# Hybrid block: RWKV mixing, sparse attention and gated convolutional FFN

A Trainium2 kernel in Tile, and a series of changes to it. Each change is traced through the code, then its result is given.

The kernel normalises 512 tokens of width 1024, splits activations and weights into a high and a low F32R part, and forms each dense projection as three matmul passes that accumulate in one PSUM bank. `wnext` streams weights through `raw`, `whi` and `wlo` slots in the order in which `weight_tiles` yields them. A loop over four head pairs prepares the RWKV vectors and Gram blocks, a chunk loop carries the recurrent state, and compressed, selected and window attention follow, then the gated projections and the FFN. PSUM is shared out as four `mm`, two `a` and two `b` banks. Tile derives waits and slot releases from the accesses, and `tc.manual_schedule` sections hold the named engines to code order.

## The kernel

This version passes the check below. Parts that the changes do not touch are left out, as marked.

~~~python
import math
from contextlib import ExitStack
import numpy as np
import concourse.bass as bass
import concourse.tile as tile
from concourse import mybir
from concourse._compat import with_exitstack
F32 = mybir.dt.float32
F32R = mybir.dt.float32r
I32 = mybir.dt.int32
AF = mybir.ActivationFunctionType
ALU = mybir.AluOpType
AX = mybir.AxisListType
PSUM = bass.MemoryType.PSUM
DRAM = bass.MemoryType.DRAM
S = 512
D = 1024
NT = S // 128
KT = D // 128
DH = 64
H = 8
NH2 = H // 2
C = 64
NCH = S // C
DFF = 2816
NF = DFF // 128
NCMP = 31
NEG = -1e30
NGA = 1
NGB = 7
DECAY = math.exp(-0.5)
O_Q, O_KC, O_VC, O_KS, O_VS, O_KW, O_VW, O_GATE, O_RWKV, O_GA, O_GB = (
    0, 512, 640, 768, 896, 1024, 1152, 1280, 1304, 3096, 4120)
W_SW = O_RWKV - O_KS
ROWS = {}
# ... lines 36 to 41 left out
NROWS = _n
NR0 = ROWS["ffn_norm_g"][0]
DBG = {}
def consts_array():
    p = np.arange(128)
    q = np.arange(128)
    ident = np.eye(128)
    s, t = p[:, None] % C, q[None, :] % C
    mask = np.where(q[None, :] < C, s < t, s <= t)
    ones = (p[:, None] // DH) == (q[None, :] // DH)
    cmask = p[:, None] >= np.arange(32)[None, :] * 16 + 31
    return np.concatenate([ident, mask, ones, cmask], axis=1).astype(np.float32)
def onehot_array():
    def bucket(n):
        m = np.maximum(n, 1).astype(np.float32)
        ratio = np.log(m / np.float32(16)) / np.float32(math.log(8.0))
        large = np.minimum(16 + (ratio * np.float32(16)).astype(np.int32), 31)
        return np.where(n < 16, n, large)
    dist = 255 - np.arange(384)
    oh = np.zeros((33, dist.size), np.float32)
    ok = dist >= 0
    oh[bucket(np.maximum(dist, 0)), np.arange(dist.size)] = ok
    oh[32] = ~ok
    return oh
@with_exitstack
def hybrid_block(ctx: ExitStack, tc: tile.TileContext, A: dict, out: bass.AP):
    nc = tc.nc
    v, sc, te = nc.vector, nc.scalar, nc.tensor
    NWARM = 22
    def dbg(name, ap):
        if name in DBG:
            nc.sync.dma_start(DBG[name], ap)
    x_in = A["x"][0]
    w_in = A["w_in"][0]
    cp = ctx.enter_context(tc.tile_pool(name="const", bufs=1))
    ps = ctx.enter_context(tc.tile_pool(name="psum", bufs=1, space=PSUM))
    hp = ctx.enter_context(tc.tile_pool(name="hT", bufs=1))
    dp = ctx.enter_context(tc.tile_pool(name="dram", bufs=1, space=DRAM))
    wp = ctx.enter_context(tc.tile_pool(name="w", bufs=1))
    def pool(name, side="left"):
        cm = tc.tile_pool(name=name, bufs=1, side=side)
        return cm, cm.__enter__()
    def close(cm):
        cm.__exit__(None, None, None)
    def bank(tag, bufs, shape=(128, 512)):
        return ps.tile(list(shape), F32, name="ps_" + tag, tag=tag, bufs=bufs)
    def mmb():
        return bank("mm", 4)
    def pa():
        return bank("a", 2)
    def pb():
        return bank("b", 2)
    def mm(o, l, r, start, stop):
        te.matmul(o, lhsT=l, rhs=r, start=start, stop=stop)
    def act(o, i, f=AF.Copy, **kw):
        sc.activation(o, i, f, **kw)
    def tt(o, a, b, op):
        v.tensor_tensor(o, a, b, op=op)
    def ts(o, a, s1, s2, op0=ALU.mult, op1=ALU.add):
        if s2 is None:
            v.tensor_scalar(o, a, s1, None, op0=op0)
        else:
            v.tensor_scalar(o, a, s1, s2, op0=op0, op1=op1)
    def stt(o, a, s, b, op0=ALU.mult, op1=ALU.add):
        v.scalar_tensor_tensor(o, a, s, b, op0=op0, op1=op1)
    kc = cp.tile([128, 416], F32, name="kc")
    ident, mask, ones, cmask = kc[:, 0:128], kc[:, 128:256], kc[:, 256:384], kc[:, 384:416]
    prm = cp.tile([128, NROWS], F32, name="prm")
    cw = cp.tile([128, 4, 2 * NF], F32, name="cw")
    xp_cm, xp = pool("x")
    xt = xp.tile([128, NT, D], F32, name="xt")
    eps1 = xp.tile([128, 1], F32, name="eps1")
    v.memset(eps1, 1e-6)
    one = xp.tile([128, 1], F32, name="one")
    v.memset(one, 1.0)
    act(one, one, AF.Sqrt)
    pr0 = xp.tile([8, 128], F32, name="pr0")
    for t in range(NT):
        nc.sync.dma_start(xt[:, t], x_in[128 * t:128 * t + 128])
    sc.dma_start(ident, A["consts"][:, 0:128])
    sc.dma_start(pr0, A["attn_norm_g"][0].rearrange("(r p) -> r p", p=128))
    pra = xp.tile([NR0, 128], F32, name="pra")
    for name in ("rwkv_mu", "rwkv_w0", "rwkv_a0", "rwkv_k_k", "rwkv_k_a", "rwkv_r_k", "rwkv_ln_g", "rwkv_ln_b"):
        r0, n = ROWS[name]
        src = A[name]
        if name == "rwkv_r_k":
            src = src.rearrange("l h d -> l (h d)")
        nc.gpsimd.dma_start(pra[r0:r0 + n], src[0].rearrange("(r p) -> r p", p=128))
    nc.gpsimd.dma_start(kc[:, 128:416], A["consts"][:, 128:416])
    ang = cp.tile([128, 8], F32, name="ang")
    pt = pa()
    te.transpose(pt[:, 0:8], pr0, ident[0:8, 0:8])
    v.tensor_copy(ang, pt[:, 0:8])
    def col(name, i=0):
        r0, n = ROWS[name]
        return prm[:, r0 + i:r0 + i + 1]
    def cols(name):
        r0, n = ROWS[name]
        return prm[:, r0:r0 + n]
    def rstd(ap, n, eps=1e-6, tag=""):
        p, w = ap.shape
        m, y = (cp.tile([128, 32], F32, name=k, tag=k + tag, bufs=2)[0:p, 0:w] for k in ("rs_m", "rs_y"))
        ts(m, ap, 1.0 / n, eps)
        ts(ap.bitcast(I32), m.bitcast(I32), -0.5, float(0x5f3759df))
        for i in range(3):
            tt(y, ap, ap, ALU.mult)
            stt(y, y, -0.5, m, ALU.mult, ALU.mult)
            stt(ap, y, 1.5, ap, ALU.add, ALU.mult)
    def square_sums(ss, h, xt, t, hf):
        cs = slice(512 * hf, 512 * hf + 512)
        act(h[:, cs], xt[:, t, cs], AF.Square, accum_out=ss[:, t, hf:hf + 1])
    def pair_transposes(gcols, hh, hl, hs, pair):
        cs = slice(256 * pair, 256 * pair + 256)
        pts = [pa(), pa(), pb(), pb()]
        def part(k):
            return pts[k % 4][:, 256 * (k // 4):256 * (k // 4) + 256]
        for j in range(4):
            for k in (j, j + 4):
                for i in range(2):
                    te.transpose(part(k)[:, 128 * i:128 * i + 128], hs[2 * pair + i][:, 128 * k:128 * k + 128], ident)
        for k in range(KT):
            act(hh[:, k, cs], part(k), AF.Copy, scale=gcols[:, k:k + 1])
            stt(hl[:, k, cs], part(k), gcols[:, k:k + 1], hh[:, k, cs].bitcast(F32), ALU.mult, ALU.subtract)
    def norm_tiles(pool_):
        return (cp.tile([128, NT, 2], F32, name="ss", tag="ss"),
                [pool_.tile([128, D], F32, name="h", tag="h", bufs=NT) for _ in range(NT)])
    hh = hp.tile([128, KT, S], F32R, name="hh", tag="hh")
    hl = hp.tile([128, KT, S], F32R, name="hl", tag="hl")
    def weight_tiles():
        def cols(w, o, kt=KT, eng=v):
            return w[:, o:o + 128], kt, 128, eng
        def rows(w, o, n, kt=KT, eng=v):
            step = 1024 // n
            for i, k0 in enumerate(range(0, kt, step)):
                kn = min(step, kt - k0)
                yield w[128 * k0:128 * (k0 + kn), o:o + n], kn, n, eng[i] if type(eng) is list else eng
        pool_ = nc.gpsimd
        yield cols(w_in, O_RWKV + 1536, eng=pool_)
        yield cols(w_in, O_RWKV + 1664, eng=pool_)
        for p in range(NH2):
            for o in (512, 0, 1024):
                yield cols(w_in, O_RWKV + o + 128 * p)
        yield cols(w_in, O_KC)
        yield from rows(w_in, O_Q, 512, eng=[v, pool_, ("spare", pool_), v])
        yield cols(w_in, O_VC)
        yield from rows(w_in, O_KS, 256, eng=[v, ("spare", v)])
        for m in range(NGA):
            yield cols(w_in, O_GA + 128 * m)
        yield from rows(w_in, O_KW, 280, eng=pool_)
        for m in range(NGA, KT):
            if m < 4:
                for s4 in range(m if m > NGA else 0, m + 1):
                    for s_ in "kv":
                        yield A["cmp_w1_" + s_][0][512 * s4:512 * s4 + 512], 4, 256, None
            yield cols(w_in, O_GA + 128 * m)
        for m in range(NGB):
            yield cols(w_in, O_GB + 128 * m)
        for m in range(KT):
            if m + NGB < KT:
                yield cols(w_in, O_GB + 128 * (m + NGB), eng=pool_ if m else v)
            yield cols(A["w_proj_b"][0], 128 * m, NH2, eng=pool_)
        for m in range(KT):
            yield cols(A["w_proj_a"][0], 128 * m, NH2)
        yield from rows(A["w_out"][0], 0, 512)
        yield from rows(A["w_out"][0], 512, 512, eng=())
        for f in range(NF):
            yield cols(A["w_up"][0], DFF + 128 * f)
            yield cols(A["w_up"][0], 128 * f)
        for hf in range(2):
            yield from rows(A["w_down"][0], 512 * hf, 512, NF)
    wtiles = weight_tiles()
    loads, ahead, late = [], [], []
    def wload():
        nxt = next(wtiles, None)
        if nxt is not None:
            src, kt, n, eng = nxt
            raw = wp.tile([128, kt, n], F32, name="raw", tag="raw", bufs=3)
            nc.sync.dma_start(raw, src.rearrange("(k p) n -> p k n", p=128))
            loads.append((raw, kt, n, eng))
    def wsplit():
        if loads and urgent and loads[0][3] != ():
            with tc.high_priority():
                wsplit_()
        else:
            wsplit_()
    urgent = []
    def wsplit_():
        if loads:
# ... lines 230 to 237 left out
            else:
                hi = wp.tile([128, kt, n], F32R, name="whi", tag="whi", bufs=2)
# ... lines 240 to 243 left out
                lo = wp.tile([128, kt, n], F32R, name="wlo", tag="wlo", bufs=2)
            eng.tensor_tensor(lo, raw, hi.bitcast(F32), op=ALU.subtract)
            ahead.append((hi, lo))
    def wnext(kt, n):
        wload()
        if loads and loads[0][3] != ():
            wsplit()
        w = ahead.pop(0)
        assert list((w if type(w) is not tuple else w[0]).shape) == [128, kt, n]
        return w
    _, hs = norm_tiles(xp)
    ssx = xp.tile([128, NT], F32, name="ssx")
# ... lines 256 to 258 left out
    def rstd2(r):
        m, y, z = (xp.tile([128, 2], F32, name=k, tag=k, bufs=2) for k in ("rx_m", "rx_y", "rx_z"))
        act(y, r, AF.Sqrt, scale=1.0 / D, bias=eps1)
        ts(m, r, 1.0 / D, 1e-6)
        v.reciprocal(y, y)
        tt(z, y, y, ALU.mult)
        stt(z, z, -0.5, m, ALU.mult, ALU.mult)
        stt(r, z, 1.5, y, ALU.add, ALU.mult)
    def scaled(eng, t, c0=0, n=D):
        o, i, r = hs[t][:, c0:c0 + n], xt[:, t, c0:c0 + n], ssx[:, t:t + 1]
        if eng is sc:
            act(o, i, AF.Copy, scale=r)
        else:
            ts(o, i, r, None)
    with tc.manual_schedule(engines={getattr(mybir.EngineType, e) for e in ("PE", "Activation", "DVE", "Pool")}):
# ... lines 274 to 282 left out
        def turn(t, k):
            te.transpose(pts[k][:, 128 * t:128 * t + 128], hs[t][:, 128 * k:128 * k + 128], ident)
# ... lines 285 to 289 left out
        hi = wp.tile([128, KT, 128], F32R, name="whi", tag="whi", bufs=2)
        lo = wp.tile([128, KT, 128], F32R, name="wlo", tag="wlo", bufs=2)
# ... lines 292 to 319 left out
    omm = cp.tile([128, 14], F32, name="omm")
    ts(omm, cols("rwkv_mu"), -1.0, 1.0)
    w0h = cp.tile([128, 4], F32, name="w0h")
    ts(w0h, cols("rwkv_w0"), 0.5, None)
    kah = cp.tile([128, 4], F32, name="kah")
    ts(kah, cols("rwkv_k_a"), 0.5, None)
    a0h = cp.tile([128, 4], F32, name="a0h")
    ts(a0h, cols("rwkv_a0"), 0.5, None)
    oma = cp.tile([128, 4], F32, name="oma")
# ... lines 329 to 332 left out
    def run(g):
        while True:
            try:
                next(g)
            except StopIteration as e:
                return e.value
    def dense_fm_g(xh, xl, kt=KT):
        hi, lo = wnext(kt, 128)
        p = mmb()
        for k in range(kt):
            mm(p, hi[:, k], xh[:, k], k == 0, False)
            mm(p, hi[:, k], xl[:, k], False, False)
            if 4 * k == 3 * kt - 4:
                yield
        for k in range(kt):
            mm(p, lo[:, k], xh[:, k], False, k == kt - 1)
        return p
    def dense_fm(xh, xl, kt=KT):
        return run(dense_fm_g(xh, xl, kt))
    gp_cm, gp = pool("tb", "right")
# ... lines 353 to 356 left out
    AR = mp.tile([128, NH2, NCH, 2, C], F32, name="AR", tag="AR")
    AB = abp.tile([128, NCH, NH2, 2, 128], F32, name="AB")
    BKT = rp.tile([128, NCH, NH2, 2, DH], F32, name="BKT")
    UV = rp.tile([128, NCH, NH2, 2, DH], F32, name="UV")
    BO = gp.tile([128, 4, S], F32, name="BO", tag="BO")
    PC = rp.tile([128, NH2, NCH], F32, name="PC")
    sg = gp.tile([128, S], F32, name="sg", tag="sg")
    g2 = gp.tile([128, 512], F32, name="g2", tag="g2")
    scanm = tp.tile([128, NCH, C], F32, name="scanm")
    v.memset(scanm, 1.0)
    v.memset(scanm[:, :, 0:1], 0.0)
    wa = tp.tile([128, 512], F32, name="wa")
    nc.gpsimd.dma_start(wa[0:64], A["rwkv_w2"][0])
    nc.gpsimd.dma_start(wa[64:128], A["rwkv_a2"][0])
    nc.gpsimd.dma_start(g2, A["rwkv_g2"][0])
    def shift_mix(p, m, dst):
        mu = col("rwkv_mu", m)
        act(dst, p, AF.Copy, scale=omm[:, m:m + 1])
        stt(dst[:, 1:], p[:, :-1], mu, dst[:, 1:])
    def t2(name, bufs=1):
        return tp.tile([128, S], F32, name=name, tag=name, bufs=bufs)
# ... lines 378 to 383 left out
    prb = tp.tile([NROWS - NR0, 128], F32, name="prb")
    for name, (r0, n) in ROWS.items():
        if r0 >= NR0:
# ... lines 387 to 393 left out
            else:
                nc.gpsimd.dma_start(prb[r0:r0 + n], src[0].rearrange("(r p) -> r p", p=128))
    cr = tp.tile([88, 2, 128], F32, name="cr")
    nc.gpsimd.dma_start(cr[0:44, 0], A["conv_w"][0, 0].rearrange("(r p) -> r p", p=128))
    nc.gpsimd.dma_start(cr[44:88, 0], A["conv_w"][0, 1].rearrange("(r p) -> r p", p=128))
    nc.gpsimd.dma_start(cr[0:44, 1], A["conv_w"][0, 2].rearrange("(r p) -> r p", p=128))
    nc.gpsimd.dma_start(cr[44:88, 1], A["conv_b"][0].rearrange("(r p) -> r p", p=128))
    def chunks(ap):
        return ap.rearrange("p (c t) -> p c t", t=C)
    def late_params():
        pt = pa()
        te.transpose(pt[:, 0:NROWS - NR0], prb, ident[0:NROWS - NR0, 0:NROWS - NR0])
        v.tensor_copy(prm[:, NR0:NROWS], pt[:, 0:NROWS - NR0])
        ts(qg8, col("q_norm_g"), 0.125, None)
        pt = pa()
        te.transpose(pt[:, 0:88], cr[:, 0], ident[0:88, 0:88])
        te.transpose(pt[:, 88:176], cr[:, 1], ident[0:88, 0:88])
        v.tensor_copy(cw.rearrange("p a f -> p (a f)"), pt[:, 0:176])
    qg8 = cp.tile([128, 1], F32, name="qg8")
    L = {}
    def keys_of(p):
        kx = t2("kx", 2)
        shift_mix(dense_fm(hh, hl), 4 + p, kx)
        L[p] = dict(kx=kx)
    def decays(p):
        cs = slice(128 * p, 128 * p + 128)
        zw, za = pa(), pb()
        mm(zw, wa[0:64, cs], xw[0:64], True, True)
        mm(za, wa[64:128, cs], xw[64:128], True, True)
        cl = t2("cl")
        act(cl, zw, AF.Tanh, scale=0.5, bias=w0h[:, p:p + 1])
        aa = t2("aa", 2)
        act(aa, za, AF.Tanh, scale=0.5, bias=a0h[:, p:p + 1])
        ts(cl, cl, -0.5 * DECAY, -0.5 * DECAY)
        cum = t2("cum")
        v.tensor_tensor_scan(out=cum, data0=scanm.rearrange("p c t -> p (c t)"), data1=cl, initial=0.0,
                             op0=ALU.mult, op1=ALU.add)
        ep = tp.tile([128, NCH, C + 1], F32, name="ep", tag="ep", bufs=2)
        v.memset(ep[:, :, 0:1], 1.0)
        act(ep[:, :, 1:], chunks(cum), AF.Exp)
        pi = t2("pi", 2)
        act(pi, cum, AF.Exp, scale=-1.0)
        v.tensor_copy(PC[:, p, :, None], ep[:, :, C:C + 1])
        L[p].update(aa=aa, ep=ep, pi=pi)
    def head_sums(src):
        o = [pa(), pb()]
        for i in range(2):
            for r in range(2):
                a, b = slice(64 * r, 64 * r + 64), slice(64 * (r ^ i), 64 * (r ^ i) + 64)
                cs = slice(256 * i, 256 * i + 256)
                mm(o[i][b, 0:256], ones[a, a], src[a, cs], True, True)
        return o
    EXCH = [(slice(0, 128), slice(0, 128), 0), (slice(0, 64), slice(64, 128), 1), (slice(64, 128), slice(0, 64), 1)]
    def norms(p):
        kx = L[p]["kx"]
        kk = t2("kk", 2)
        act(kk, kx, AF.Square, scale=col("rwkv_k_k", p))
        ss = head_sums(kk)
        rn = t2("rn", 2)
        for i in range(2):
            ts(kk[:, 256 * i:256 * i + 256], ss[i][:, 0:256], 1e-24, None, op0=ALU.max)
        act(kk, kk, AF.Ln)
        for d, s_, i in EXCH:
            cs = slice(256 * i, 256 * i + 256)
            act(rn[d, cs], kk[s_, cs], AF.Exp, scale=-0.5)
        L[p].update(kk=kk, rn=rn)
    def receptance(p):
        rx = t2("rx", 2)
        shift_mix(dense_fm(hh, hl), p, rx)
        L[p]["rx"] = rx
    def values_of(p):
        vx = t2("vx")
        shift_mix(dense_fm(hh, hl), 8 + p, vx)
        L[p]["vx"] = vx
    def values_tok(p):
        vx = L[p]["vx"]
        pt = pb()
        for i in range(4):
            te.transpose(pt[:, 128 * i:128 * i + 128], vx[:, 128 * i:128 * i + 128], ident)
        for r in range(2):
            for cc in range(2):
                act(UV[64 - 64 * r:128 - 64 * r, cc::2, p, r, :],
                    pt[64 * cc:64 * cc + 64].rearrange("p (c r d) -> p c r d", r=2, d=DH)[:, :, r, :])
    def vectors(p):
        kx, aa, ep, pi, kk, rn, rx, vx = (L[p][k] for k in ("kx", "aa", "ep", "pi", "kk", "rn", "rx", "vx"))
        stt(AR[:, p, :, 1, :], chunks(rx), 1.0, ep[:, :, 1:], ALU.mult, ALU.mult)
        stt(kk, kx, col("rwkv_k_k", p), rn, ALU.mult, ALU.mult)
        stt(AR[:, p, :, 0, :], chunks(kk), -1.0, ep[:, :, 0:C], ALU.mult, ALU.mult)
        stt(kk, aa, 1.0, kk, ALU.add, ALU.mult)
        bh = tp.tile([128, NCH, 3, C], F32, name="bh", tag="bh")
        stt(bh[:, :, 0, :], chunks(kk), 0.5, chunks(pi), ALU.mult, ALU.mult)
        v.tensor_copy(bh[64:128, :, 2, :], bh[64:128, :, 0, :])
        ts(aa, aa, kah[:, p:p + 1], oma[:, p:p + 1])
        stt(kx, kx, 1.0, aa, ALU.mult, ALU.mult)
        stt(bh[:, :, 1, :], chunks(kx), 1.0, chunks(pi), ALU.mult, ALU.mult)
        tv = t2("tv")
        stt(tv, rx, col("rwkv_r_k", p), kx, ALU.mult, ALU.mult)
        L[p].update(bh=bh, tv=tv)
    def bonus(p):
        bs = head_sums(L[p]["tv"])
        for d, s_, i in EXCH:
            cs = slice(256 * i, 256 * i + 256)
            tt(BO[d, p, cs], bs[i][s_, 0:256], L[p]["vx"][d, cs], ALU.mult)
    def gram(p):
        bh = L[p]["bh"]
        ptr = [pb(), pa()]
        for c in range(NCH):
            for r in range(2):
                rs = slice(64 * r, 64 * r + 64)
                te.transpose(ptr[r][:, 64 * c:64 * c + 64], bh[rs, c, r:r + 2].rearrange("p a t -> p (a t)"),
                             ident[rs, rs])
        for r in range(2):
            act(BKT[:, :, p, r, :], ptr[r].rearrange("p (c j) -> p c j", c=NCH))
        for c0 in range(0, NCH, 4):
            ptr = [mmb(), mmb()] if c0 else [pb(), pa()]
            for i in range(4):
                for r in range(2):
                    rs = slice(64 * r, 64 * r + 64)
                    mm(ptr[r][:, 128 * i:128 * i + 128], bh[rs, c0 + i, r:r + 2].rearrange("p a t -> p (a t)"),
                       AR[rs, p, c0 + i].rearrange("p a t -> p (a t)"), True, True)
            for r in range(2):
                tt(AB[:, c0:c0 + 4, p, r, :], ptr[r].rearrange("p (c t) -> p c t", c=4),
                   mask[:, None, :].to_broadcast([128, 4, 128]), ALU.mult)
    keys_of(0)
    decays(0)
    norms(0)
    receptance(0)
    values_of(0)
    late_params()
    for p in range(NH2):
        if p + 1 < NH2:
            keys_of(p + 1)
        values_tok(p)
        vectors(p)
        if p + 1 < NH2:
            receptance(p + 1)
        gram(p)
        bonus(p)
        if p + 1 < NH2:
            norms(p + 1)
            decays(p + 1)
        if p + 1 < NH2:
            values_of(p + 1)
        if p + 2 == NH2:
            kcp = dense_fm(hh, hl)
    dbg("AR", AR)
    dbg("BO", BO)
    close(tp_cm)
    m2_cm, m2 = pool("mix2")
    sg_cm, sgp = pool("sig")
    spare = sgp.tile([128, 2, 1024], F32R, name="spare", tag="sg0")
    sg1 = sgp.tile([128, 4, S], F32, name="sg1", tag="sg1")
    tp_cm, tp = pool("rinv")
    ABq = [AB.rearrange("p c a r t -> p (c a) r t")[:, :, g, :] for g in range(2)]
    inv = tp.tile([128, 2, 32, 32], F32, name="inv", tag="inv")
    Nn, Tn = inv[:, 0], inv[:, 1]
    nc.gpsimd.memset(Tn, 0.0)
    nc.gpsimd.memset(Tn.rearrange("p t s -> p (t s)")[:, 0:1024:33], 1.0)
    for g in range(2):
        for b in range(2):
# ... lines 554 to 556 left out
    for k in range(31):
        m, n = 31 - k, k + 1
        tm = tp.tile([128, 256], F32, name="Tm", tag="Tm")
# ... lines 560 to 588 left out
    def dense_tok(*a, **kw):
        return run(dense_tok_g(*a, **kw))
    QK = m2.tile([128, 4096], F32, name="QK", tag="QK")
# ... lines 592 to 594 left out
    vt = m2.tile([128, NT, 2, 128], F32, name="vt")
    gts = m2.tile([128, NT, 24], F32, name="gts")
    qss = m2.tile([128, NT, 8], F32, name="qss")
    kss = m2.tile([128, 2, NT, 2], F32, name="kss")
    KC = m2.tile([128, 2, 2, 32], F32R, name="KC")
    def heads(ap):
        return ap.rearrange("p (h d) -> p h d", d=DH)
    def windows(a, p):
        for g in range(2):
            for r in range(2):
                act(Dc[64 * r:64 * r + 64, a, g, :], p[64 * g:64 * g + 64, r::2])
# ... lines 606 to 621 left out
    vd = dp.tile([8, 16 * 385], F32, name="vd")
    sc.dma_start(vd.rearrange("h (i m) -> h i m", m=385)[:, :, 0:384], vb[:, None, :].to_broadcast([8, 16, 384]))
    def kv_proj(b, n):
        bkv = yield from dense_tok_g(n, hh, hl)
        for t in range(NT):
            act(kn[:, t, b], bkv[t][:, 0:128])
            for g in range(2):
                act(bkv[t][:, 384:448], bkv[t][:, 64 * g:64 * g + 64], AF.Square, accum_out=kss[:, b, t, g:g + 1])
            act(vt[:, t, b], bkv[t][:, 128:256])
            if b == 1:
                act(gts[:, t], bkv[t][:, 256:280], AF.Tanh, scale=0.5)
        if b == 1:
            norm_keys(1)
    def norm_keys(b):
        rstd(kss[:, b].rearrange("p t h -> p (t h)"), DH)
        for t in range(NT):
            nc.gpsimd.tensor_tensor(heads(kn[:, t, b]), heads(kn[:, t, b]),
                                    kss[:, b, t, :, None].to_broadcast([128, 2, DH]), op=ALU.mult)
    run(kv_proj(0, 256))
    sg0 = sgp.tile([128, 4, S], F32, name="sg0", tag="sg0")
# ... lines 642 to 650 left out
    def half(g, b):
        return slice(64 * g + 32 * b, 64 * g + 32 * b + 32)
    def below(q0):
        ptr = [pa(), pb()]
        for i in range(16):
            for g in range(2):
                mm(ptr[g][half(g, 1), 32 * i:32 * i + 32], ABq[g][half(g, 0), q0 + i, 32:64], Y1[half(g, 0), q0 + i],
                   True, True)
        for g in range(2):
            act(Y1[half(g, 1), q0:q0 + 16].rearrange("p q s -> p (q s)"), ptr[g][half(g, 1)])
    def left(q0):
        ptr = [pa(), pb()]
        for i in range(16):
            for g in range(2):
                mm(ptr[g][half(g, 0), 32 * i:32 * i + 32], Y1[half(g, 1), q0 + i], ABq[g][half(g, 1), q0 + i, 32:64],
                   True, True)
        for g in range(2):
            act(ABq[g][half(g, 0), q0:q0 + 16, 32:64], ptr[g][half(g, 0)].rearrange("p (q t) -> p q t", t=32))
    fill = kv_proj(1, 280)
    urgent.clear()
    with tc.manual_schedule(engines={mybir.EngineType.PE, mybir.EngineType.Pool}):
        for m in range(NGA):
            act(siga[m], dense_fm(hh, hl))
        below(0)
        below(16)
        next(fill)
        left(0)
        next(fill)
        left(16)
        next(fill)
        norm_keys(0)
        rstd(qss.rearrange("p t h -> p (t h)"), DH)
        for t in range(NT):
            nc.gpsimd.tensor_tensor(heads(qn[:, t]), heads(qn[:, t]), qss[:, t, :, None].to_broadcast([128, 8, DH]),
                                    op=ALU.mult)
    dbg("AB", AB)
    close(tp_cm)
    kv1 = fill
    tp_cm, tp = pool("rseq")
    kg = col("k_norm_g")
    vcb = kc[:, 128:384].rearrange("p (b d) -> p b d", d=DH)
    def compress():
        Rk = [sg1[:, 2 * a:2 * a + 2].rearrange("p m s -> p (m s)").rearrange("p (j g n) -> p j g n", j=16, g=2)
              for a in range(2)]
        for a, s_ in enumerate("kv"):
            v.memset(Rk[a][:, :, :, 31:32], 0.0)
            r0 = ROWS["cmp_pe_" + s_][0]
            for g in range(2):
                dv = Dc[:, a, g].rearrange("p (n j) -> p j n", j=8)
                for jh in range(2):
                    tt(Rk[a][:, 8 * jh:8 * jh + 8, g, 0:31], dv[:, :, jh:31 + jh],
                       prm[:, r0 + 8 * jh:r0 + 8 * jh + 8, None].to_broadcast([128, 8, 31]), ALU.add)
        cw2, hid, hidT, kcd = (QK[:, o:o + 256] for o in range(3072, 4096, 256))
        cw2 = cw2.rearrange("p (a m d) -> p a m d", a=2, m=2)
        hidT = hidT.rearrange("p (m a n) -> p m a n", m=2, a=2)
        kcd = kcd[0:32].rearrange("p (g a d) -> p g a d", g=2, a=2)
        kcs = cp.tile([32, 2], F32, name="kcs")
# ... lines 708 to 721 left out
        tt(hid, hid, hx, ALU.mult)
        act(hid, hid, AF.Tanh, scale=math.sqrt(2.0 / math.pi))
        stt(hid, hid, 1.0, hx, ALU.add, ALU.mult)
        yield
        pt = mmb()
        for m in range(2):
            te.transpose(pt[:, 128 * m:128 * m + 128], hid[:, 128 * m:128 * m + 128], ident)
        act(hidT.rearrange("p m a n -> p (m a n)"), pt[:, 0:256])
        yield
        kc_ps = mmb()
        for g in range(2):
            for m in range(2):
                mm(kc_ps[0:32, 64 * g:64 * g + 64], hidT[:, m, 0, 32 * g:32 * g + 32], cw2[:, 0, m], m == 0, m == 1)
        nc.gpsimd.memset(vcb, 0.0)
        for g in range(2):
            for e in range(2):
                bs = slice(64 * g + 32 * e, 64 * g + 32 * e + 32)
                for m in range(2):
                    mm(kc_ps[bs, 128:192], hidT[:, m, 1, 32 * g:32 * g + 32], cw2[:, 1, m], m == 0, m == 1)
        for g in range(2):
            for e in range(2):
                bs = slice(64 * g + 32 * e, 64 * g + 32 * e + 32)
                act(vcb[bs, 2 * g + e], kc_ps[bs, 128:192], AF.Copy, scale=0.5)
        for g in range(2):
            act(kcd[:, g, 0], kc_ps[0:32, 64 * g:64 * g + 64], AF.Copy, scale=0.5)
            act(kcd[:, g, 1], kcd[:, g, 0], AF.Square, accum_out=kcs[:, g:g + 1])
        rstd(kcs, DH)
        for g in range(2):
            ts(kcd[:, g, 1], kcd[:, g, 0], kcs[:, g:g + 1], None)
            ts(kcd[:, g, 0], kcd[:, g, 0], kcs[:, g:g + 1], None)
        yield
        pt = mmb()
        for g in range(2):
            te.transpose(pt[:, 32 * g:32 * g + 32], kcd[:, g].rearrange("p a d -> p (a d)"), ident[0:32, 0:32])
        ptv = pt[:, 0:64].rearrange("p (g n) -> p g n", g=2)
        act(KC[:, :, 0], ptv, AF.Copy, scale=kg)
        stt(KC[:, :, 1], ptv, kg, KC[:, :, 0].bitcast(F32), ALU.mult, ALU.subtract)
    def group_norm(c0, Ys):
        n1 = tp.tile([128, H], F32, name="n1", tag="n1", bufs=2)
        bc = n1[:, :, None].to_broadcast([128, H, DH])
        v.tensor_reduce(n1, Ys, axis=AX.X, op=ALU.add)
        ts(n1, n1, -1.0 / DH, None)
        tt(Ys, Ys, bc, ALU.add)
        sq = tp.tile([128, H, DH], F32, name="sq", tag="o", bufs=2)
# ... lines 766 to 773 left out
        o = tp.tile([128, NH2, 128], F32, name="o", tag="o", bufs=2)
# ... lines 775 to 801 left out
    BT = ABf[:, 0:H * S].rearrange("p (h n) -> p h n", h=H)
    tb = [ABf[:, S * (H + m):S * (H + m) + S] for m in range(KT)]
    BC = cp.tile([128, 2, 2, 2, 56], F32, name="BC")
    def bias_rows(a):
        o = 127 - 16 * a
        nc.sync.dma_start(BT[16 * a:16 * a + 16, :, 256:512],
                          vd[:, 0:16 * 384].rearrange("h (i m) -> i h m", m=384)[:, :, o:o + 256])
    def bias_compressed():
        nc.gpsimd.memset(BC.rearrange("p j g e n -> p (j g e) n")[:, :, 31:56], NEG)
        for j in range(2):
            src = BT.rearrange("p (g j e) n -> p j g e n", g=2, j=2)[:, j]
            v.tensor_copy(BC[:, j, :, :, 0:15], src[:, :, :, 256:257].to_broadcast([128, 2, 2, 15]))
            v.tensor_copy(BC[:, j, :, :, 15:31], src[:, :, :, 271:512:16])
    fill = fill_chain()
    def hsl(r, n=64):
        return slice(64 * r, 64 * r + n)
    def x_own(c, X):
        for p in range(NH2):
            for r in range(2):
                o = hsl(1 - r)
                mm(X[hsl(r), 64 * p:64 * p + 64], AB[o, c, p, r, 0:64], UV[o, c, p, r, :], p == 0,
                   c == 0 and p == NH2 - 1)
    with tc.manual_schedule(engines={mybir.EngineType.PE}):
        M0 = Ys = gn = None
        X = pb()
        x_own(0, X)
        next(fill, None)
        for c in range(NCH):
            Y = pa()
# ... lines 831 to 838 left out
            Xs = tp.tile([128, NH2, DH], F32, name="Xs", tag="Xs", bufs=2)
            v.tensor_copy(Xs, X[:, 0:256].rearrange("p (a d) -> p a d", d=DH))
            next(fill, None)
            U = pb()
# ... lines 843 to 847 left out
            if c < NCH - 1:
                X = pb()
                x_own(c + 1, X)
            next(fill, None)
            if c < NCH - 1:
# ... lines 853 to 856 left out
                M1 = tp.tile([128, NH2, DH], F32, name="M", tag="M", bufs=2)
# ... lines 858 to 868 left out
            if c % 2 == 0:
                Ys = tp.tile([128, H, DH], F32, name="Ys", tag="Ys", bufs=2)
# ... lines 871 to 891 left out
    qst = qk.tile([128, H, S], F32R, name="qst")
    KH = qk.tile([128, 2, 2, S], F32R, name="KH")
    KL = qk.tile([128, 2, 2, S], F32R, name="KL")
    def queries(p):
        pt = pa()
        for t in range(NT):
            te.transpose(pt[:, 128 * t:128 * t + 128], qn[:, t, 128 * p:128 * p + 128], ident)
        for r in range(2):
            i, o = slice(64 * r, 64 * r + 64), slice(64 - 64 * r, 128 - 64 * r)
            act(qst[i, 2 * p + r], pt[i], AF.Copy, scale=qg8[i])
            stt(qst[o, 2 * p + r], pt[i], qg8[i], qst[i, 2 * p + r].bitcast(F32), ALU.mult, ALU.subtract)
    def keys(b):
        pt = pb()
        for t in range(NT):
            te.transpose(pt[:, 128 * t:128 * t + 128], kn[:, t, b], ident)
        for g in range(2):
            i = slice(64 * g, 64 * g + 64)
            act(KH[i, b, g], pt[i], AF.Copy, scale=kg[i])
            stt(KL[i, b, g], pt[i], kg[i], KH[i, b, g].bitcast(F32), ALU.mult, ALU.subtract)
        for g in range(2):
            i, o = slice(64 * g, 64 * g + 64), slice(64 - 64 * g, 128 - 64 * g)
            nc.gpsimd.dma_start(KH[o, b, g], KH[i, b, g])
            nc.gpsimd.dma_start(KL[o, b, g], KL[i, b, g])
    def ob_parts(t):
        qs = slice(128 * t, 128 * t + 128)
        act(obT[:, 0, :, qs], BO[:, :, qs])
        tt(obT[:, 1, :, qs], BO[:, :, qs], obT[:, 0, :, qs].bitcast(F32), ALU.subtract)
    KTS = {mybir.EngineType.PE}
    with tc.manual_schedule(engines=KTS):
        obT = mp.tile([128, 2, NH2, S], F32R, name="obT", tag="AR")
# ... lines 922 to 940 left out
    sC2 = gp.tile([128, 512], F32, name="sC2", tag="sg").rearrange("p (a h n) -> p a h n", a=2, n=32)
# ... lines 942 to 958 left out
    def fillers():
        for m in range(KT):
            act(siga[m], siga[m], AF.Tanh, scale=0.5)
            if m + NGB < KT:
                act(tb[m + NGB], (yield from dense_steps(hh, hl, KT)))
                yield
            act(tb[m], tb[m], AF.Tanh, scale=0.5)
            stt(tb[m], tb[m], 1.0, (yield from dense_steps(obT[:, 0], obT[:, 1], NH2)), ALU.add, ALU.mult)
            yield
    fill = fillers()
    def filler(n):
        for _ in range(n):
            next(fill, None)
    oaT = m2.tile([128, 2, NH2, S], F32R, name="oaT", tag="QK")
    ev, tn = [0], [0]
    Ps, PTk = {}, {}
    PTs = hp.tile([128, 8, S], F32, name="PTs", tag="hh")
    Pb = [at.tile([128, 4 * S], F32, name="P0"), gp.tile([128, 4 * S], F32, name="P1", tag="BO")]
    P23 = hp.tile([128, 2, 4 * S], F32, name="P23", tag="hl")
    Pb += [P23[:, 0], P23[:, 1]]
    def evac(pt):
        PT = PTs[:, ev[0] % 8]
        if ev[0] % 2 == 0:
            act(PT, pt)
        else:
            v.tensor_copy(PT, pt)
        ev[0] += 1
        return PT
    def compressed(qt):
# ... lines 988 to 993 left out
        mx = at.tile([128, H], F32, name="mx", tag="mx", bufs=2)
# ... lines 995 to 1008 left out
    def compressed_t(qt):
        sC = sC2[:, qt % 2]
        pt = pa()
        for j in range(2):
            te.transpose(pt[:, 128 * j:128 * j + 128], sC[:, 4 * j:4 * j + 4].rearrange("p h n -> p (h n)"), ident)
        act(sC.rearrange("p h n -> p (h n)"), pt[:, 0:256])
    def scores(u, n):
        qt, g, bs = u
        qs = slice(128 * qt, 128 * qt + 128)
        N = 128 * (qt + 1)
        R = 4 * len(bs)
        P = Pb[units.index(u) % 4][:, 0:R * N].rearrange("p (r n) -> p r n", n=N)
        nm = at.tile([128, 8], F32, name="nm", tag="nm", bufs=2)
        sm = at.tile([128, 8], F32, name="sm", tag="sm", bufs=2)
# ... lines 1023 to 1047 left out
    def turns(u):
        qt, g, bs = u
        P = Ps.pop(u)
        PTk[u] = []
        for x in range(len(bs)):
            for k in range(qt + 1):
                pt = tb3 if tn[0] % 3 == 2 else pb()
                tn[0] += 1
                for i in range(4):
                    te.transpose(pt[:, 128 * i:128 * i + 128], P[:, 4 * x + i, 128 * k:128 * k + 128], ident)
                PTk[u].append((bs[x], k, evac(pt)))
    def values(u):
        qt, g, bs = u
        qs = slice(128 * qt, 128 * qt + 128)
        O = Ob[:, 256 * g:256 * g + 256]
# ... lines 1063 to 1099 left out
    mpad = me.tile([128, 48], F32, name="mpad")
    v.memset(mpad, 0.0)
    mTl = me.tile([128, KT, S], F32R, name="mTl")
    mTh = mp.tile([128, KT, S], F32R, name="mTh", tag="AR")
    for m in range(KT):
        cs = slice(128 * m, 128 * m + 128)
        pA = dense_fm(oaT[:, 0], oaT[:, 1], 4)
        ta = me.tile([128, S], F32, name="ta", tag="ta", bufs=2)
# ... lines 1108 to 1114 left out
    x1 = xr.tile([128, NT, D], F32, name="x1")
# ... lines 1116 to 1118 left out
    Wh = hp.tile([128, KT, 512], F32R, name="Wh", tag="hh")
    Wl = hp.tile([128, KT, 512], F32R, name="Wl", tag="hl")
    hh = xr.tile([128, KT, S], F32R, name="hh2")
    hl = xr.tile([128, KT, S], F32R, name="hl2")
    xpad = xr.tile([128, 32], F32, name="xpad")
    v.memset(xpad, 0.0)
    ssr = ntp.tile([128, NT], F32, name="ssr")
    gn2 = cols("ffn_norm_g")
    def add(t, hf, bank_):
        cs = slice(512 * hf, 512 * hf + 512)
        tt(x1[:, t, cs], x1[:, t, cs], bank_, ALU.add)
        square_sums(ss, hs[t], x1, t, hf)
    def norm2(pair):
        t = 2 * pair
        r = ssr[:, t:t + 2]
        tt(r, ss[:, t:t + 2, 0], ss[:, t:t + 2, 1], ALU.add)
        rstd(r, D)
        act(hs[t], x1[:, t], AF.Copy, scale=r[:, 0:1])
        ts(hs[t + 1], x1[:, t + 1], r[:, 1:2], None)
# ... lines 1138 to 1148 left out
    with tc.manual_schedule(engines=KTS):
        for t in range(NT):
            qs = slice(128 * t, 128 * t + 128)
            p = mmb()
            for w in (Wh, Wl):
                for k in range(KT):
                    mm(p, mTh[:, k, qs], w[:, k], w is Wh and k == 0, w is Wl and k == KT - 1)
                    if w is Wh:
                        mm(p, mTl[:, k, qs], w[:, k], False, False)
            add(t, 1, p)
            if t == 1:
                norm2(0)
            if t == 2:
                pair_transposes(gn2, hh, hl, hs, 0)
        norm2(1)
        lead = [mmb(), mmb()]
        tiles = [ahead.pop(0) for _ in range(2)]
        for pair in range(2):
            cs = slice(256 * pair, 256 * pair + 256)
            if pair:
                pair_transposes(gn2, hh, hl, hs, 1)
            for k in range(KT):
                for (hi, _), p in zip(tiles, lead):
                    mm(p[:, cs], hi[:, k], hh[:, k, cs], pair == 0 and k == 0, False)
                    mm(p[:, cs], hi[:, k], hl[:, k, cs], False, False)
            for (_, lo), p in zip(tiles, lead):
                for k in range(KT):
                    mm(p[:, cs], lo[:, k], hh[:, k, cs], False, pair == 1 and k == KT - 1)
    wload()
    wsplit()
# ... lines 1179 to 1184 left out
    cgv = hp.tile([128, 4, S], F32, name="cgv", tag="hh")
    aT = fp.tile([128, 2, NF, S], F32R, name="aT")
    def conv(p, f, i):
        c = cgv[:, i]
        act(c, p, AF.Identity, scale=cw[:, 2, f:f + 1], bias=cw[:, 3, f:f + 1])
        stt(c[:, 1:], p[:, :-1], cw[:, 1, f:f + 1], c[:, 1:])
        stt(c[:, 2:], p[:, :-2], cw[:, 0, f:f + 1], c[:, 2:])
        return c
    w_up = A["w_up"][0]
    for f in range(NF):
        cg = conv(dense_fm(hh, hl) if f else lead[0], NF + f, f % 2)
        act(cg, cg, AF.Silu)
        cv = conv(dense_fm(hh, hl) if f else lead[1], f, 2 + f % 2)
        tt(cv, cv, cg, ALU.mult)
        act(aT[:, 0, f], cv)
        tt(aT[:, 1, f], cv, aT[:, 0, f].bitcast(F32), ALU.subtract)
    for hf in range(2):
        bo = dense_tok(512, aT[:, 0], aT[:, 1], NF)
        for t in range(NT):
            n = 256 if hf and t == NT - 1 else 512
            for c0 in range(0, 512, n):
                cs = slice(512 * hf + c0, 512 * hf + c0 + n)
                tt(x1[:, t, cs], x1[:, t, cs], bo[t][:, c0:c0 + n], ALU.add)
                (sc if c0 else nc.sync).dma_start(out[0][128 * t:128 * t + 128, cs], x1[:, t, cs])
    close(fp_cm)
    close(xr_cm)
_INS = ['x', 'attn_norm_g', 'w_in', 'rel_bias', 'q_norm_g', 'k_norm_g', 'cmp_pe_k', 'cmp_w1_k', 'cmp_w2_k',
        'cmp_pe_v', 'cmp_w1_v', 'cmp_w2_v', 'rwkv_mu', 'rwkv_w0', 'rwkv_w2', 'rwkv_a0', 'rwkv_a2', 'rwkv_g2',
        'rwkv_k_k', 'rwkv_k_a', 'rwkv_r_k', 'rwkv_ln_g', 'rwkv_ln_b', 'w_proj_a', 'w_proj_b', 'w_out',
        'ffn_norm_g', 'w_up', 'conv_w', 'conv_b', 'w_down']
def kernel(**inputs):
# ... lines 1216 to 1218 left out
    given = {n: np.ascontiguousarray(inputs[n]) for n in _INS}
    given["consts"] = consts_array()
    given["onehot"] = onehot_array()
    arrays, aps = {}, {}
    for n, a in given.items():
        arrays[f"in_{n}_dram"] = a
        aps[n] = nc.dram_tensor(f"in_{n}_dram", a.shape, mybir.dt.from_np(a.dtype), kind="ExternalInput").ap()
    o = nc.dram_tensor("out_0_dram", (1, S, D), F32, kind="ExternalOutput").ap()
    with tile.TileContext(nc) as tc:
        hybrid_block(tc, aps, o)
    r = _run(nc, [arrays], core_ids=[0])
    return r.results[0]["out_0_dram"]
~~~

## The check

Each version is built for the chip and then run in the instruction-level simulator with its race detector on. The run must end, and the outputs must be finite and agree with the reference within bounds. A version can fail by a data race (a PSUM bank conflict among them), a semaphore race, a deadlock, NaN or inf, wrong values, a read of memory that it has not written, or a refusal by the build. The simulator fills memory that was never written with NaN and refuses most reads of bytes that still belong to an earlier tile. Tile gives a tile its slot at its first write; tiles of one tag take their slots in the order in which the code first writes them, while other ready work may be reordered; a deadlock over slots is found when the kernel is built.

## Change 1, to the kernel above

~~~diff
--- before.py
+++ after.py
@@ -436,25 +436,24 @@
         v.tensor_copy(PC[:, p, :, None], ep[:, :, C:C + 1])
         L[p].update(aa=aa, ep=ep, pi=pi)
     def head_sums(src):
-        o = [pa(), pb()]
+        o = pa()
         for i in range(2):
             for r in range(2):
                 a, b = slice(64 * r, 64 * r + 64), slice(64 * (r ^ i), 64 * (r ^ i) + 64)
                 cs = slice(256 * i, 256 * i + 256)
-                mm(o[i][b, 0:256], ones[a, a], src[a, cs], True, True)
+                mm(o[b, cs], ones[a, a], src[a, cs], True, True)
         return o
-    EXCH = [(slice(0, 128), slice(0, 128), 0), (slice(0, 64), slice(64, 128), 1), (slice(64, 128), slice(0, 64), 1)]
+    EXCH = [(slice(0, 128), slice(0, 128), slice(0, 256)), (slice(0, 64), slice(64, 128), slice(256, 512)),
+            (slice(64, 128), slice(0, 64), slice(256, 512))]
     def norms(p):
         kx = L[p]["kx"]
         kk = t2("kk", 2)
         act(kk, kx, AF.Square, scale=col("rwkv_k_k", p))
         ss = head_sums(kk)
         rn = t2("rn", 2)
-        for i in range(2):
-            ts(kk[:, 256 * i:256 * i + 256], ss[i][:, 0:256], 1e-24, None, op0=ALU.max)
+        ts(kk, ss, 1e-24, None, op0=ALU.max)
         act(kk, kk, AF.Ln)
-        for d, s_, i in EXCH:
-            cs = slice(256 * i, 256 * i + 256)
+        for d, s_, cs in EXCH:
             act(rn[d, cs], kk[s_, cs], AF.Exp, scale=-0.5)
         L[p].update(kk=kk, rn=rn)
     def receptance(p):
@@ -491,9 +490,8 @@
         L[p].update(bh=bh, tv=tv)
     def bonus(p):
         bs = head_sums(L[p]["tv"])
-        for d, s_, i in EXCH:
-            cs = slice(256 * i, 256 * i + 256)
-            tt(BO[d, p, cs], bs[i][s_, 0:256], L[p]["vx"][d, cs], ALU.mult)
+        for d, s_, cs in EXCH:
+            tt(BO[d, p, cs], bs[s_, cs], L[p]["vx"][d, cs], ALU.mult)
     def gram(p):
         bh = L[p]["bh"]
         ptr = [pb(), pa()]
~~~

The change makes head_sums write its four matmuls into one pa() tile, split by column halves, and adapts EXCH, norms and bonus to column slices. Two things are to be checked: whether matmuls from different row halves of ones that write the same partitions of this one bank are kept from colliding, and whether each EXCH entry pairs the partitions and columns that head_sums wrote.

`ones[a, a]` and `src[a, cs]` lie on partitions 64r to 64r+63, so r picks the row half of the PE array, and `b` starts at 64*(r^i). The four calls write, in order: r=0 to partitions 0-63 and r=1 to 64-127 in columns 0:256, then r=0 to 64-127 and r=1 to 0-63 in columns 256:512. All of them now name `o = pa()`, 512 fp32 columns, which is one 2 KiB bank.

The second call (rows 64-127) and the third (rows 0-63) therefore write partitions 64-127 of one bank back to back. Disjoint columns do not separate them: the Trainium skill, "PSUM — Partial Sum Buffer", states that matmuls from different row tiles of one tiling mode collide on one bank and quadrant and that software must order them. They share no data and run on one engine, whose program order is not a wait, and `head_sums` puts none between them.

The pairing is right: head r's sums sit at 64r for columns 0:256 and at 64*(1-r) for 256:512, as `EXCH` reads them. The writes to `o` still race, on a chip too, first in `norms(0)`.

Verdict: it fails with a data race.

Result: the version failed with a data race.

~~~text
PsumBankConflict: PSUM bank conflict (core 0): PE WRITE(ps_a_410) and the earlier PE WRITE(ps_a_410) both use PSUM bank 1, partitions 64-95, and nothing orders them: the earlier instruction is PE instruction #139 and engine PE is only synchronized with PE instructions through #130. PSUM collision: two Tensor Engine matmuls from different row tiles (stationary operands at SBUF partitions 64 and 0, tiling mode 64x64) write the same PSUM bank quadrant (partitions 64-127 and 64-127) without ordering. The PE array runs different row tiles of one tiling mode concurrently; on trn2 this is NRT error 1004 (PSUM_COLLISION) at 4 or more fp32 columns per matmul and silently wrong sums at 1-2 columns. Order the two with a semaphore wait, or put them on different banks. (neuron-cc's scheduler fences such pairs, in a pass concourse does not run; Tile serializes the accesses to each PSUM bank.)
[cut]
~~~

## Change 2, to the kernel above

~~~diff
--- before.py
+++ after.py
@@ -118,7 +118,7 @@
     pr0 = xp.tile([8, 128], F32, name="pr0")
     for t in range(NT):
         nc.sync.dma_start(xt[:, t], x_in[128 * t:128 * t + 128])
-    sc.dma_start(ident, A["consts"][:, 0:128])
+    sc.dma_start(kc, A["consts"])
     sc.dma_start(pr0, A["attn_norm_g"][0].rearrange("(r p) -> r p", p=128))
     pra = xp.tile([NR0, 128], F32, name="pra")
     for name in ("rwkv_mu", "rwkv_w0", "rwkv_a0", "rwkv_k_k", "rwkv_k_a", "rwkv_r_k", "rwkv_ln_g", "rwkv_ln_b"):
@@ -127,7 +127,6 @@
         if name == "rwkv_r_k":
             src = src.rearrange("l h d -> l (h d)")
         nc.gpsimd.dma_start(pra[r0:r0 + n], src[0].rearrange("(r p) -> r p", p=128))
-    nc.gpsimd.dma_start(kc[:, 128:416], A["consts"][:, 128:416])
     ang = cp.tile([128, 8], F32, name="ang")
     pt = pa()
     te.transpose(pt[:, 0:8], pr0, ident[0:8, 0:8])
@@ -411,15 +410,14 @@
         v.tensor_copy(cw.rearrange("p a f -> p (a f)"), pt[:, 0:176])
     qg8 = cp.tile([128, 1], F32, name="qg8")
     L = {}
-    def keys_of(p):
+    def front(p):
+        cs = slice(128 * p, 128 * p + 128)
         kx = t2("kx", 2)
-        shift_mix(dense_fm(hh, hl), 4 + p, kx)
-        L[p] = dict(kx=kx)
-    def decays(p):
-        cs = slice(128 * p, 128 * p + 128)
+        pk = dense_fm(hh, hl)
         zw, za = pa(), pb()
         mm(zw, wa[0:64, cs], xw[0:64], True, True)
         mm(za, wa[64:128, cs], xw[64:128], True, True)
+        shift_mix(pk, 4 + p, kx)
         cl = t2("cl")
         act(cl, zw, AF.Tanh, scale=0.5, bias=w0h[:, p:p + 1])
         aa = t2("aa", 2)
@@ -434,28 +432,17 @@
         pi = t2("pi", 2)
         act(pi, cum, AF.Exp, scale=-1.0)
         v.tensor_copy(PC[:, p, :, None], ep[:, :, C:C + 1])
-        L[p].update(aa=aa, ep=ep, pi=pi)
-    def head_sums(src):
-        o = [pa(), pb()]
-        for i in range(2):
-            for r in range(2):
-                a, b = slice(64 * r, 64 * r + 64), slice(64 * (r ^ i), 64 * (r ^ i) + 64)
-                cs = slice(256 * i, 256 * i + 256)
-                mm(o[i][b, 0:256], ones[a, a], src[a, cs], True, True)
-        return o
-    EXCH = [(slice(0, 128), slice(0, 128), 0), (slice(0, 64), slice(64, 128), 1), (slice(64, 128), slice(0, 64), 1)]
+        L[p] = dict(kx=kx, aa=aa, ep=ep, pi=pi)
     def norms(p):
         kx = L[p]["kx"]
         kk = t2("kk", 2)
         act(kk, kx, AF.Square, scale=col("rwkv_k_k", p))
-        ss = head_sums(kk)
+        ss = pa()
+        mm(ss, ones, kk, True, True)
         rn = t2("rn", 2)
-        for i in range(2):
-            ts(kk[:, 256 * i:256 * i + 256], ss[i][:, 0:256], 1e-24, None, op0=ALU.max)
-        act(kk, kk, AF.Ln)
-        for d, s_, i in EXCH:
-            cs = slice(256 * i, 256 * i + 256)
-            act(rn[d, cs], kk[s_, cs], AF.Exp, scale=-0.5)
+        ts(rn, ss, 1e-24, None, op0=ALU.max)
+        act(rn, rn, AF.Ln)
+        act(rn, rn, AF.Exp, scale=-0.5)
         L[p].update(kk=kk, rn=rn)
     def receptance(p):
         rx = t2("rx", 2)
@@ -488,12 +475,10 @@
         stt(bh[:, :, 1, :], chunks(kx), 1.0, chunks(pi), ALU.mult, ALU.mult)
         tv = t2("tv")
         stt(tv, rx, col("rwkv_r_k", p), kx, ALU.mult, ALU.mult)
-        L[p].update(bh=bh, tv=tv)
-    def bonus(p):
-        bs = head_sums(L[p]["tv"])
-        for d, s_, i in EXCH:
-            cs = slice(256 * i, 256 * i + 256)
-            tt(BO[d, p, cs], bs[i][s_, 0:256], L[p]["vx"][d, cs], ALU.mult)
+        L[p]["bh"] = bh
+        bs = pa()
+        mm(bs, ones, tv, True, True)
+        tt(BO[:, p], bs, vx, ALU.mult)
     def gram(p):
         bh = L[p]["bh"]
         ptr = [pb(), pa()]
@@ -514,24 +499,20 @@
             for r in range(2):
                 tt(AB[:, c0:c0 + 4, p, r, :], ptr[r].rearrange("p (c t) -> p c t", c=4),
                    mask[:, None, :].to_broadcast([128, 4, 128]), ALU.mult)
-    keys_of(0)
-    decays(0)
+    front(0)
     norms(0)
     receptance(0)
     values_of(0)
     late_params()
     for p in range(NH2):
         if p + 1 < NH2:
-            keys_of(p + 1)
+            front(p + 1)
+            norms(p + 1)
         values_tok(p)
         vectors(p)
         if p + 1 < NH2:
             receptance(p + 1)
         gram(p)
-        bonus(p)
-        if p + 1 < NH2:
-            norms(p + 1)
-            decays(p + 1)
         if p + 1 < NH2:
             values_of(p + 1)
         if p + 2 == NH2:
~~~

The change loads kc with one DMA, merges keys_of and decays into front, sums heads by one full matmul with ones, and moves norms and the bonus product earlier. Two things are to be checked: whether the slots of kx, kk, rn, aa, ep and pi suffice with heads p and p+1 both live, and whether ones as a full operand sums each head separately.

`kx`, `kk`, `rn`, `aa`, `ep`, `pi` and `rx` each have bufs=2. In trip p, `front(p + 1)` and `norms(p + 1)` take the second slots while `vectors(p)` still has to read the first. Head p's slots next go to head p+2, in trip p+1, and `vectors(p)`, their last reader, stands before that in the code. The single slots also clear: `vx` is last read by `tt(BO[:, p], bs, vx, ALU.mult)`, ahead of `values_of(p + 1)`, and `bh` by `gram(p)`, ahead of `vectors(p + 1)`. `front`, `receptance` and `values_of` still take weights at offsets 512, 0, 1024, as `weight_tiles` yields them.

`ones` is 1 where p // 64 equals q // 64, and `sc.dma_start(kc, A["consts"])` loads all 128+128+128+32 = 416 columns. A matmul forms `lhsT.T @ rhs`, so row m of `ss` sums only the 64 partitions of m's half. Each sum already lies on its own head's partitions, 512 columns fill one bank, and neither `rn` nor `BO[:, p]` needs an exchange.

Verdict: it passes the check.

Result: the version passed the check.

## Change 3, on top of change 2

~~~diff
--- before.py
+++ after.py
@@ -118,7 +118,7 @@
     pr0 = xp.tile([8, 128], F32, name="pr0")
     for t in range(NT):
         nc.sync.dma_start(xt[:, t], x_in[128 * t:128 * t + 128])
-    sc.dma_start(kc, A["consts"])
+    sc.dma_start(ident, A["consts"][:, 0:128])
     sc.dma_start(pr0, A["attn_norm_g"][0].rearrange("(r p) -> r p", p=128))
     pra = xp.tile([NR0, 128], F32, name="pra")
     for name in ("rwkv_mu", "rwkv_w0", "rwkv_a0", "rwkv_k_k", "rwkv_k_a", "rwkv_r_k", "rwkv_ln_g", "rwkv_ln_b"):
@@ -127,6 +127,7 @@
         if name == "rwkv_r_k":
             src = src.rearrange("l h d -> l (h d)")
         nc.gpsimd.dma_start(pra[r0:r0 + n], src[0].rearrange("(r p) -> r p", p=128))
+    nc.gpsimd.dma_start(kc[:, 128:416], A["consts"][:, 128:416])
     ang = cp.tile([128, 8], F32, name="ang")
     pt = pa()
     te.transpose(pt[:, 0:8], pr0, ident[0:8, 0:8])
~~~

The change splits the single load of kc into a load of ident on the scalar queue and a load of columns 128:416 on the gpsimd queue. Two things are to be checked: whether the two DMAs together write every column of kc that is later read, and whether each reader of mask, ones and cmask waits for the gpsimd load.

`kc` is one tile of [128, 416]. The scalar queue writes columns 0:128 from the same columns of `A["consts"]`, and the gpsimd queue writes 128:416, again from the same columns. That is 128 + 288 = 416, the width that `consts_array` concatenates, so `ident`, `mask`, `ones` and `cmask` are all filled. The ranges are disjoint and the pool has bufs=1, so both loads land in the one slot and their relative order does not matter.

The gpsimd load is traced before `pt = pa()` and the first transpose. That transpose reads `ident[0:8, 0:8]` and depends on the scalar load. `mm(ss, ones, kk, True, True)` and `mm(bs, ones, tv, True, True)` read columns 256:384, and `gram` reads `mask` at 128:256; each overlaps the gpsimd write, so Tile makes PE or the vector engine wait for that DMA's full completion. `cmask` at 384:416 lies in the same transfer. The later `nc.gpsimd.memset(vcb, 0.0)` rewrites 128:384, but follows `gram` in the code, so Tile holds it behind those reads.

Verdict: it passes the check.

Result: the version passed the check.

## Change 4, to the kernel above

~~~diff
--- before.py
+++ after.py
@@ -738,9 +738,6 @@
                 bs = slice(64 * g + 32 * e, 64 * g + 32 * e + 32)
                 for m in range(2):
                     mm(kc_ps[bs, 128:192], hidT[:, m, 1, 32 * g:32 * g + 32], cw2[:, 1, m], m == 0, m == 1)
-        for g in range(2):
-            for e in range(2):
-                bs = slice(64 * g + 32 * e, 64 * g + 32 * e + 32)
                 act(vcb[bs, 2 * g + e], kc_ps[bs, 128:192], AF.Copy, scale=0.5)
         for g in range(2):
             act(kcd[:, g, 0], kc_ps[0:32, 64 * g:64 * g + 64], AF.Copy, scale=0.5)
@@ -1167,8 +1164,8 @@
             cs = slice(256 * pair, 256 * pair + 256)
             if pair:
                 pair_transposes(gn2, hh, hl, hs, 1)
-            for k in range(KT):
-                for (hi, _), p in zip(tiles, lead):
+            for (hi, _), p in zip(tiles, lead):
+                for k in range(KT):
                     mm(p[:, cs], hi[:, k], hh[:, k, cs], pair == 0 and k == 0, False)
                     mm(p[:, cs], hi[:, k], hl[:, k, cs], False, False)
             for (_, lo), p in zip(tiles, lead):
@@ -1199,13 +1196,11 @@
         act(aT[:, 0, f], cv)
         tt(aT[:, 1, f], cv, aT[:, 0, f].bitcast(F32), ALU.subtract)
     for hf in range(2):
+        cs = slice(512 * hf, 512 * hf + 512)
         bo = dense_tok(512, aT[:, 0], aT[:, 1], NF)
         for t in range(NT):
-            n = 256 if hf and t == NT - 1 else 512
-            for c0 in range(0, 512, n):
-                cs = slice(512 * hf + c0, 512 * hf + c0 + n)
-                tt(x1[:, t, cs], x1[:, t, cs], bo[t][:, c0:c0 + n], ALU.add)
-                (sc if c0 else nc.sync).dma_start(out[0][128 * t:128 * t + 128, cs], x1[:, t, cs])
+            tt(x1[:, t, cs], x1[:, t, cs], bo[t], ALU.add)
+            nc.sync.dma_start(out[0][128 * t:128 * t + 128, cs], x1[:, t, cs])
     close(fp_cm)
     close(xr_cm)
 _INS = ['x', 'attn_norm_g', 'w_in', 'rel_bias', 'q_norm_g', 'k_norm_g', 'cmp_pe_k', 'cmp_w1_k', 'cmp_w2_k',
~~~

The change copies each kc_ps block into vcb right after its matmuls, runs the lead hi matmuls one bank at a time, and stores the last output tile whole. Two things are to be checked: whether each act reads its kc_ps block complete and apart from matmuls in that bank, and whether the columns of both pairs in lead still accumulate from a correct start.

For each (g, e) two matmuls, m=0 with start and m=1 with stop, fill `kc_ps[bs, 128:192]` in quadrant 2g+e. The `act` now follows them and reads the same range, so it depends on both. The next block's matmul writes another quadrant of that bank; Tile serialises two engines' accesses to one bank of one tile, so PE waits for the `act`. That `act` needs only matmuls already ahead in PE's order and the Pool memset of `vcb`, so no circle forms. A start clears bits, not data, so the finished key sums in `kc_ps[0:32, 0:128]` survive.

In `lead` each `p` is its own `mmb` bank, and per bank the sequence is unchanged: k from 0 to 7, `hh` then `hl`. At pair 0, k=0 the start clears the whole bank's bits, as the Trainium skill, "PSUM — Partial Sum Buffer", states. Columns 256:512 stay clear until pair 1, whose first matmul overwrites and whose later ones add.

The whole stores cover 2 halves of 512 columns for 4 tiles, each issued after its `tt` on `x1`.

Verdict: it passes the check.

Result: the version passed the check.

## Change 5, to the kernel above

~~~diff
--- before.py
+++ after.py
@@ -667,8 +667,7 @@
         for g in range(2):
             act(ABq[g][half(g, 0), q0:q0 + 16, 32:64], ptr[g][half(g, 0)].rearrange("p (q t) -> p q t", t=32))
     fill = kv_proj(1, 280)
-    urgent.clear()
-    with tc.manual_schedule(engines={mybir.EngineType.PE, mybir.EngineType.Pool}):
+    with tc.manual_schedule(engines={mybir.EngineType.PE}):
         for m in range(NGA):
             act(siga[m], dense_fm(hh, hl))
         below(0)
@@ -678,14 +677,13 @@
         next(fill)
         left(16)
         next(fill)
-        norm_keys(0)
-        rstd(qss.rearrange("p t h -> p (t h)"), DH)
-        for t in range(NT):
-            nc.gpsimd.tensor_tensor(heads(qn[:, t]), heads(qn[:, t]), qss[:, t, :, None].to_broadcast([128, 8, DH]),
-                                    op=ALU.mult)
     dbg("AB", AB)
     close(tp_cm)
     kv1 = fill
+    rstd(qss.rearrange("p t h -> p (t h)"), DH)
+    for t in range(NT):
+        nc.gpsimd.tensor_tensor(heads(qn[:, t]), heads(qn[:, t]), qss[:, t, :, None].to_broadcast([128, 8, DH]),
+                                op=ALU.mult)
     tp_cm, tp = pool("rseq")
     kg = col("k_norm_g")
     vcb = kc[:, 128:384].rearrange("p (b d) -> p b d", d=DH)
~~~

The change drops urgent.clear(), leaves Pool out of the manual schedule, removes the norm_keys(0) call and moves the qss scaling of qn after the block. Two things are to be checked: whether kn of branch 0 is scaled by its rstd before keys reads it, and whether wsplit with urgent still filled gets its raw, whi and wlo slots in an order PE can follow.

`run(kv_proj(0, 256))` copies the projected keys unscaled into `kn[:, t, 0]` and their sums of squares into `kss[:, 0]`; its tail `if b == 1:` skips branch 0. The scaling was the work of `norm_keys(0)`, which turns `kss[:, 0]` into its rstd in place and multiplies `kn` by it. In the passing kernel it can stand only once, since a second call would take the rstd of an rstd, and the diff deletes it. `keys(0)` then transposes unscaled keys and applies only `kg` into `KH[i, b, g]` and `KL`. Every key keeps its own root mean square, different per token and group, so the scores of that branch are wrong.

In the printed lines `urgent` only chooses whether `wsplit_()` runs under `tc.high_priority()`. The three `raw`, two `whi` and two `wlo` slots are still first written in code order, and PE stays in code order, so a slot waits only for earlier splits and matmuls. The moved `qss` scaling uses tiles outside the closed pool and still precedes `queries`. The run ends with finite, wrong outputs.

Verdict: it gives wrong values.

Result: the version gave wrong values.

~~~text
output 0 (1, 512, 1024): relative error 2.084e-01 (under 2e-2 is asked for); farthest at (0, 319, 339): 0.8438050746917725 for -0.9293297529220581
~~~

## Change 6, to the kernel above

~~~diff
--- before.py
+++ after.py
@@ -127,7 +127,6 @@
         if name == "rwkv_r_k":
             src = src.rearrange("l h d -> l (h d)")
         nc.gpsimd.dma_start(pra[r0:r0 + n], src[0].rearrange("(r p) -> r p", p=128))
-    nc.gpsimd.dma_start(kc[:, 128:416], A["consts"][:, 128:416])
     ang = cp.tile([128, 8], F32, name="ang")
     pt = pa()
     te.transpose(pt[:, 0:8], pr0, ident[0:8, 0:8])
@@ -150,23 +149,57 @@
     def square_sums(ss, h, xt, t, hf):
         cs = slice(512 * hf, 512 * hf + 512)
         act(h[:, cs], xt[:, t, cs], AF.Square, accum_out=ss[:, t, hf:hf + 1])
+    def transposes(gcols, hh, hl, hs):
+        for k in range(KT):
+            pt = mmb() if k < 4 else pa() if k < 6 else pb()
+            for t in range(NT):
+                te.transpose(pt[:, 128 * t:128 * t + 128], hs[t][:, 128 * k:128 * k + 128], ident)
+            act(hh[:, k], pt, AF.Copy, scale=gcols[:, k:k + 1])
+            stt(hl[:, k], pt, gcols[:, k:k + 1], hh[:, k].bitcast(F32), ALU.mult, ALU.subtract)
     def pair_transposes(gcols, hh, hl, hs, pair):
         cs = slice(256 * pair, 256 * pair + 256)
-        pts = [pa(), pa(), pb(), pb()]
-        def part(k):
-            return pts[k % 4][:, 256 * (k // 4):256 * (k // 4) + 256]
-        for j in range(4):
-            for k in (j, j + 4):
+        for k2 in range(KT // 2):
+            pt = pa() if k2 < 2 else pb()
+            for k in (2 * k2, 2 * k2 + 1):
                 for i in range(2):
-                    te.transpose(part(k)[:, 128 * i:128 * i + 128], hs[2 * pair + i][:, 128 * k:128 * k + 128], ident)
-        for k in range(KT):
-            act(hh[:, k, cs], part(k), AF.Copy, scale=gcols[:, k:k + 1])
-            stt(hl[:, k, cs], part(k), gcols[:, k:k + 1], hh[:, k, cs].bitcast(F32), ALU.mult, ALU.subtract)
+                    o = 256 * (k % 2) + 128 * i
+                    te.transpose(pt[:, o:o + 128], hs[2 * pair + i][:, 128 * k:128 * k + 128], ident)
+            for k in (2 * k2, 2 * k2 + 1):
+                src = pt[:, 256 * (k % 2):256 * (k % 2) + 256]
+                act(hh[:, k, cs], src, AF.Copy, scale=gcols[:, k:k + 1])
+                stt(hl[:, k, cs], src, gcols[:, k:k + 1], hh[:, k, cs].bitcast(F32), ALU.mult, ALU.subtract)
     def norm_tiles(pool_):
         return (cp.tile([128, NT, 2], F32, name="ss", tag="ss"),
                 [pool_.tile([128, D], F32, name="h", tag="h", bufs=NT) for _ in range(NT)])
     hh = hp.tile([128, KT, S], F32R, name="hh", tag="hh")
     hl = hp.tile([128, KT, S], F32R, name="hl", tag="hl")
+    _, hs = norm_tiles(xp)
+    ssx = xp.tile([128, NT], F32, name="ssx")
+    for t in range(NT):
+        act(hs[t], xt[:, t], AF.Square, accum_out=ssx[:, t:t + 1])
+    for t in (0, 2):
+        rstd(ssx[:, t:t + 2], D)
+        ts(hs[t], xt[:, t], ssx[:, t:t + 1], None)
+        if t:
+            act(hs[t + 1], xt[:, t + 1], AF.Copy, scale=ssx[:, t + 1:t + 2])
+        else:
+            ts(hs[t + 1], xt[:, t + 1], ssx[:, t + 1:t + 2], None)
+    transposes(ang, hh, hl, hs)
+    pt = mmb()
+    te.transpose(pt[:, 0:NR0], pra, ident[0:NR0, 0:NR0])
+    v.tensor_copy(prm[:, 0:NR0], pt[:, 0:NR0])
+    omm = cp.tile([128, 14], F32, name="omm")
+    ts(omm, cols("rwkv_mu"), -1.0, 1.0)
+    w0h = cp.tile([128, 4], F32, name="w0h")
+    ts(w0h, cols("rwkv_w0"), 0.5, None)
+    kah = cp.tile([128, 4], F32, name="kah")
+    ts(kah, cols("rwkv_k_a"), 0.5, None)
+    a0h = cp.tile([128, 4], F32, name="a0h")
+    ts(a0h, cols("rwkv_a0"), 0.5, None)
+    oma = cp.tile([128, 4], F32, name="oma")
+    ts(oma, cols("rwkv_k_a"), -0.5, 1.0)
+    dbg("hh", hh.bitcast(F32))
+    dbg("hl", hl.bitcast(F32))
     def weight_tiles():
         def cols(w, o, kt=KT, eng=v):
             return w[:, o:o + 128], kt, 128, eng
~~~

The change removes the load of kc[:, 128:416], regroups pair_transposes, and adds a norm, transpose and parameter section ahead of weight_tiles while the later one stays. Two things are to be checked: whether mask, ones and cmask are written before their first read, and whether hs, ssx, hh, hl and omm hold right values and obtain slots when both sections produce them.

`kc` holds `ident` in columns 0:128, `mask` in 128:256, `ones` in 256:384 and `cmask` in 384:416. `sc.dma_start(ident, A["consts"][:, 0:128])` stays, and the line that brought 128:416 is deleted. The added section uses only `ident`, in `transposes` and for `pra`, so it gets by. After `keys_of(0)` and `decays(0)`, `norms(0)` calls `head_sums(kk)`, whose first matmul reads `ones[a, a]` with a = 0:64: columns 256:320 of `kc`, not written by then. `nc.gpsimd.memset(vcb, 0.0)` also lands there, but stands in `compress`, behind these reads. `gram` meets `mask` later still, since its `bh` is built from the `rn` of `norms(0)`.

The doubled section stops nothing earlier. Tag `h` has bufs=NT, so the second four tiles wait for the transposes that read the first four. `ssx` and `omm` have one slot each, freed by accesses that precede in the code. `hh` and `hl` are the same two tiles, written again. The kernel breaks at the read of `kc`.

Verdict: it reads memory that it has not written, or goes out of bounds.

Result: the version read memory that it had not written, or went out of bounds.

~~~text
RuntimeError: Attempt to read data for sbuf tensor kc_69 (id: 6) accessed memory that's uninitialized
~~~
